# Gate LoRA: replicated tail weights and row-tiled second projection in the RWKV mixer

A Trainium2 kernel in raw Bass, reviewed for correctness before it was run.

## The reference

~~~python
import jax, jax.numpy as jnp
from jax import lax
import numpy as np
D_MODEL = 1024
BATCH = 1
SEQ = 512
DEPTH = 2
N_MIXERS = 2
CHUNK = 128
GMLP_WIDTH = D_MODEL
GMLP_GROUPS = 8
GMLP_GROUP_DIM = GMLP_WIDTH // GMLP_GROUPS
RWKV_HEAD = 64
RWKV_HEADS = D_MODEL // RWKV_HEAD
DECAY_LORA = 64
AAA_LORA = 64
MV_LORA = 32
GATE_LORA = 160
D_FF = 4 * D_MODEL
N_A = (DEPTH + 1) // 2
N_B = DEPTH // 2
N_VRES = max(N_B - 1, 0)
ALPHA = (2.0 * DEPTH) ** 0.25
BETA = (8.0 * DEPTH) ** -0.25
LN_EPS = 1e-5
GN_EPS = 64e-5
kernel_name = 'hybrid_gmlp_rwkv7_deepnorm_trunk'
def _layer_norm(x, g, b, eps):
    xf = x.astype(jnp.float32)
    mean = jnp.mean(xf, axis=-1, keepdims=True)
    var = jnp.mean(jnp.square(xf - mean), axis=-1, keepdims=True)
    y = (xf - mean) * lax.rsqrt(var + eps)
    return (y * g.astype(jnp.float32) + b.astype(jnp.float32)).astype(x.dtype)
def _gmlp_mixer(x, w_in, vn_g, vn_b, ws, bs, w_out):
    B, S, _ = x.shape
    z = jax.nn.gelu(x @ w_in, approximate=False)
    u, v = jnp.split(z, 2, axis=-1)
    v = _layer_norm(v, vn_g, vn_b, LN_EPS)
    v = v.reshape(B, S // CHUNK, CHUNK, GMLP_GROUPS, GMLP_GROUP_DIM)
    causal = jnp.tril(jnp.ones((CHUNK, CHUNK), dtype=bool))
    ws_c = jnp.where(causal[None], ws, jnp.zeros_like(ws)).astype(v.dtype)
    mixed = jnp.einsum('gts,bcsgd->bctgd', ws_c, v) + bs.T[None, None, :, :, None]
    gated = u * mixed.reshape(B, S, GMLP_WIDTH)
    return gated @ w_out
def _token_shift(x):
    return jnp.pad(x, ((0, 0), (1, 0), (0, 0)))[:, :-1, :]
def _wkv7(r, decay, k, v, kk, b):
    xs = tuple(jnp.moveaxis(t.astype(jnp.float32), 1, 0) for t in (r, decay, k, v, kk, b))
    Bsz, _, H, N = r.shape
    def step(state, inp):
        r_t, w_t, k_t, v_t, kk_t, b_t = inp
        sa = jnp.einsum('bhij,bhj->bhi', state, -kk_t)
        state = (state * w_t[:, :, None, :] + sa[..., None] * b_t[:, :, None, :]
                 + v_t[..., None] * k_t[:, :, None, :])
        y = jnp.einsum('bhij,bhj->bhi', state, r_t)
        return state, y
    s0 = jnp.zeros((Bsz, H, N, N), jnp.float32)
    _, ys = lax.scan(step, s0, xs)
    return jnp.moveaxis(ys, 0, 1)
def _rwkv7_mixer(x, v_first, mu, w_rkv, w0, w1, w2, a0, a1, a2, g1, g2,
                 k_k, k_a, r_k, gn_g, gn_b, w_o, vres):
    B, S, D = x.shape
    H, N = RWKV_HEADS, RWKV_HEAD
    xx = _token_shift(x) - x
    xr, xw, xk, xv, xa, xg = (x + xx * mu[i] for i in range(6))
    r = xr @ w_rkv[0]
    k = xk @ w_rkv[1]
    v = xv @ w_rkv[2]
    w_log = -jax.nn.softplus(-(w0 + jnp.tanh(xw @ w1) @ w2)) - 0.5
    decay = jnp.exp(-jnp.exp(w_log.astype(jnp.float32)))
    a = jax.nn.sigmoid(a0 + (xa @ a1) @ a2)
    g = jax.nn.sigmoid(xg @ g1) @ g2
    if vres is None:
        v_first = v
    else:
        v0, v1, v2 = vres
        v = v + (v_first - v) * jax.nn.sigmoid(v0 + (xv @ v1) @ v2)
    kk = (k * k_k).reshape(B, S, H, N).astype(jnp.float32)
    kk = kk / jnp.maximum(jnp.sqrt(jnp.sum(kk * kk, axis=-1, keepdims=True)), 1e-12)
    k = k * (1.0 + (a - 1.0) * k_a)
    rh = r.reshape(B, S, H, N)
    kh = k.reshape(B, S, H, N)
    vh = v.reshape(B, S, H, N)
    ah = a.reshape(B, S, H, N).astype(jnp.float32)
    y = _wkv7(rh, decay.reshape(B, S, H, N), kh, vh, kk, kk * ah)
    mean = jnp.mean(y, axis=-1, keepdims=True)
    var = jnp.mean(jnp.square(y - mean), axis=-1, keepdims=True)
    y = ((y - mean) * lax.rsqrt(var + GN_EPS)).reshape(B, S, D)
    y = (y * gn_g.astype(jnp.float32) + gn_b.astype(jnp.float32)).astype(x.dtype)
    bonus = (jnp.sum(rh * kh * r_k, axis=-1, keepdims=True) * vh).reshape(B, S, D)
    return ((y + bonus) * g) @ w_o, v_first
def setup_inputs(seed: int = 0) -> dict:
    key = jax.random.key(seed)
    ks = iter(jax.random.split(key, 40))
    def nrm(shape, scale):
        return jax.random.normal(next(ks), shape, jnp.float32) * scale
    lin = jnp.arange(D_MODEL, dtype=jnp.float32) / (D_MODEL - 1)
    ratio = jnp.arange(N_B, dtype=jnp.float32) / max(N_B - 1, 1)
    decay_speed = -7.0 + 5.0 * lin[None, :] ** (0.85 + ratio[:, None] ** 0.5)
    return {
        'x': nrm((BATCH, SEQ, D_MODEL), 1.0),
        'ln1_g': 1.0 + nrm((DEPTH, D_MODEL), 0.02),
        'ln1_b': nrm((DEPTH, D_MODEL), 0.02),
        'ln2_g': 1.0 + nrm((DEPTH, D_MODEL), 0.02),
        'ln2_b': nrm((DEPTH, D_MODEL), 0.02),
        'ffn_w1': nrm((DEPTH, D_MODEL, D_FF), D_MODEL ** -0.5),
        'ffn_w2': nrm((DEPTH, D_FF, D_MODEL), D_FF ** -0.5 * BETA),
        'gm_w_in': nrm((N_A, D_MODEL, 2 * GMLP_WIDTH), D_MODEL ** -0.5),
        'gm_vn_g': 1.0 + nrm((N_A, GMLP_WIDTH), 0.02),
        'gm_vn_b': nrm((N_A, GMLP_WIDTH), 0.02),
        'gm_ws': nrm((N_A, GMLP_GROUPS, CHUNK, CHUNK), CHUNK ** -0.5),
        'gm_bs': 1.0 + nrm((N_A, GMLP_GROUPS, CHUNK), 0.1),
        'gm_w_out': nrm((N_A, GMLP_WIDTH, D_MODEL), GMLP_WIDTH ** -0.5 * BETA),
        'rw_mu': jax.random.uniform(next(ks), (N_B, 6, D_MODEL), jnp.float32),
        'rw_w_rkv': nrm((N_B, 3, D_MODEL, D_MODEL), D_MODEL ** -0.5),
        'rw_w0': decay_speed + 0.5 + nrm((N_B, D_MODEL), 0.1),
        'rw_w1': nrm((N_B, D_MODEL, DECAY_LORA), D_MODEL ** -0.5),
        'rw_w2': nrm((N_B, DECAY_LORA, D_MODEL), 0.1 * DECAY_LORA ** -0.5),
        'rw_a0': nrm((N_B, D_MODEL), 0.1),
        'rw_a1': nrm((N_B, D_MODEL, AAA_LORA), D_MODEL ** -0.5),
        'rw_a2': nrm((N_B, AAA_LORA, D_MODEL), 0.1 * AAA_LORA ** -0.5),
        'rw_g1': nrm((N_B, D_MODEL, GATE_LORA), D_MODEL ** -0.5),
        'rw_g2': nrm((N_B, GATE_LORA, D_MODEL), GATE_LORA ** -0.5),
        'rw_k_k': 0.85 + nrm((N_B, D_MODEL), 0.05),
        'rw_k_a': 1.0 + nrm((N_B, D_MODEL), 0.05),
        'rw_r_k': -0.04 + nrm((N_B, RWKV_HEADS, RWKV_HEAD), 0.1),
        'rw_gn_g': 1.0 + nrm((N_B, D_MODEL), 0.02),
        'rw_gn_b': nrm((N_B, D_MODEL), 0.02),
        'rw_w_o': nrm((N_B, D_MODEL, D_MODEL), D_MODEL ** -0.5 * BETA),
        'rw_v0': 1.0 + nrm((N_VRES, D_MODEL), 0.1),
        'rw_v1': nrm((N_VRES, D_MODEL, MV_LORA), D_MODEL ** -0.5),
        'rw_v2': nrm((N_VRES, MV_LORA, D_MODEL), 0.1 * MV_LORA ** -0.5),
    }
def reference(x, ln1_g, ln1_b, ln2_g, ln2_b, ffn_w1, ffn_w2,
              gm_w_in, gm_vn_g, gm_vn_b, gm_ws, gm_bs, gm_w_out,
              rw_mu, rw_w_rkv, rw_w0, rw_w1, rw_w2, rw_a0, rw_a1, rw_a2,
              rw_g1, rw_g2, rw_k_k, rw_k_a, rw_r_k, rw_gn_g, rw_gn_b, rw_w_o,
              rw_v0, rw_v1, rw_v2):
    h = x
    v_first = None
    for i in range(DEPTH):
        j = i // N_MIXERS
        if i % N_MIXERS == 0:
            mix = _gmlp_mixer(h, gm_w_in[j], gm_vn_g[j], gm_vn_b[j], gm_ws[j],
                              gm_bs[j], gm_w_out[j])
        else:
            vres = None if j == 0 else (rw_v0[j - 1], rw_v1[j - 1], rw_v2[j - 1])
            mix, v_first = _rwkv7_mixer(h, v_first, rw_mu[j], rw_w_rkv[j], rw_w0[j],
                                        rw_w1[j], rw_w2[j], rw_a0[j], rw_a1[j], rw_a2[j],
                                        rw_g1[j], rw_g2[j], rw_k_k[j], rw_k_a[j],
                                        rw_r_k[j], rw_gn_g[j], rw_gn_b[j], rw_w_o[j], vres)
        h = _layer_norm(ALPHA * h + mix, ln1_g[i], ln1_b[i], LN_EPS)
        f = jnp.square(jax.nn.relu(h @ ffn_w1[i])) @ ffn_w2[i]
        h = _layer_norm(ALPHA * h + f, ln2_g[i], ln2_b[i], LN_EPS)
    return h
_drawn_inputs = setup_inputs
def setup_inputs(seed=0):
    import zlib
    import numpy as np
    out = dict(_drawn_inputs(seed))
    spreads = {}
    factors = {'gm_vn_g': 8.0,
     'gm_vn_b': 8.0,
     'rw_w1': 8.0,
     'rw_w2': 8.0,
     'rw_a0': 6.705,
     'rw_a1': 7.191,
     'rw_a2': 7.186,
     'rw_k_k': 6.154,
     'rw_k_a': 4.955,
     'rw_gn_g': 8.0,
     'rw_gn_b': 8.0}
    for name, (base, spread) in spreads.items():
        noise = np.random.default_rng([zlib.crc32(name.encode()), seed]).standard_normal(out[name].shape)
        drawn = base * np.exp(spread * noise) if base else spread * noise
        out[name] = __import__('jax').numpy.asarray(drawn.astype(out[name].dtype))
    for name, factor in factors.items():
        out[name] = (out[name] * factor).astype(out[name].dtype)
    return out
~~~

## The kernel before

This version passed the check below.

Parts that the change does not touch are left out, as marked.

~~~python
import math
from contextlib import ExitStack
import concourse.bass as bass
from concourse import mybir
P = 128
SLOTS = 4
LN_EPS = 1e-5
GN_EPS = 64e-5
BASE = 8
LEVELS = (8, 16)
Q = 32
ALU = mybir.AluOpType
ACT = mybir.ActivationFunctionType
AX = mybir.AxisListType
F32 = mybir.dt.float32
F32R = mybir.dt.float32r
class Tally:
    def __init__(self, sem):
        self.sem, self.n = sem, 0
    def inc(self, instruction):
        instruction.then_inc(self.sem, 1)
        self.n += 1
# ... lines 23 to 32 left out
def trunk(nc, x, ln1_g, ln1_b, ln2_g, ln2_b, ffn_w1, ffn_w2, gm_w_in, gm_vn_g, gm_vn_b, gm_ws, gm_bs,
          gm_w_out, rw_mu, rw_w_rkv, rw_w0, rw_w1, rw_w2, rw_a0, rw_a1, rw_a2, rw_g1, rw_g2, rw_k_k,
          rw_k_a, rw_r_k, rw_gn_g, rw_gn_b, rw_w_o, out):
    _, S, D = x.shape
    depth, _, FF = ffn_w1.shape
    GROUPS = gm_ws.shape[1]
    TT, KT, FT = S // P, D // P, FF // P
    ALPHA = (2.0 * depth) ** 0.25
    HALF = D // 2
    HEADS, N = rw_r_k.shape[1:]
    LORA, GLORA = rw_w1.shape[2], rw_g1.shape[2]
    HH = HEADS // 2
    PAIRS = HH // 2
    DECAY = -math.exp(-0.5)
    MID = P // 2
    assert (S, D, HALF) == (512, 1024, 512) and GROUPS == KT and HH * N == HALF
    def rows(w, c0=0):
        v = w.rearrange("(k p) n -> k p n", p=P)
        return lambda k: v[k, :, c0:c0 + D]
    def columns(w):
        v = w.rearrange("(k p) (f c) -> f p k c", p=P, c=P)
        return lambda f: v[f]
    stream = [("v", "rows", KT, rows(gm_w_in[0], D)), ("u", "columns", KT, columns(gm_w_in[0][:, 0:D])),
              ("gm_out", "rows", KT, rows(gm_w_out[0])),
              ("up0", "columns", FT, columns(ffn_w1[0])), ("down0", "rows", FT, rows(ffn_w2[0])),
              ("key", "rows", KT, rows(rw_w_rkv[0, 1])), ("receptance", "rows", KT, rows(rw_w_rkv[0, 0])),
              ("value", "rows", KT, rows(rw_w_rkv[0, 2])), ("rw_out", "rows", KT, rows(rw_w_o[0])),
              ("up1", "columns", FT, columns(ffn_w1[1])), ("down1", "rows", FT, rows(ffn_w2[1]))]
    KIND, COUNT = {s[0]: s[1] for s in stream}, {s[0]: s[2] for s in stream}
    row_products = [s[0] for s in stream if s[1] == "rows"]
    SLABS = sum(s[2] for s in stream)
    first_slab, first_act, at, act_at = {}, {}, 0, 0
    for name, kind, count, _ in stream:
        first_slab[name] = at
        at += count
        if kind == "rows":
            first_act[name] = act_at
            act_at += count
    with ExitStack() as ctx:
        here = [(nc.sbuf_base + 31) // 32 * 32]
        def sb(name, shape, dtype=F32, at=None):
            size = 4
            for s in shape[1:]:
                size *= s
            where = here[0] if at is None else at
            if at is None:
                here[0] += (size + 31) // 32 * 32
            place[name] = where
            return nc.alloc_sbuf_tensor_at(name, shape, dtype, offset=where)
        place = {}
        def sem(name):
            return ctx.enter_context(nc.semaphore(name))
# ... lines 85 to 89 left out
        PAD = 8
# ... lines 91 to 104 left out
        gatedT = sb("gatedT", [P, KT, S], at=place["big"] + 32768)
        ws_in = sb("ws_in", [P, GROUPS, P], at=place["big"] + 49152)
        wsT = sb("wsT", [P, GROUPS, P], at=place["big"] + 53248)
        bs_all = sb("bs_all", [P, GROUPS, P], at=place["big"] + 57344)
        cursor = [0, 0]
        def over(name, shape):
            size = 4
            for n in shape[1:]:
                size *= n
            where, cursor[0] = cursor[0], cursor[0] + (size + 31) // 32 * 32
            assert cursor[0] <= cursor[1], name
            return sb(name, shape, at=where)
        cursor[:] = place["big"] + (FT * S - 4 * D) * 4, place["gains"]
        k_k, k_a, r_k = (over(name, [P, D]) for name in ("k_k", "k_a", "r_k"))
        start = over("start", [P, 2, PAIRS, P])
        cursor[:] = place["relu"], place["relu"] + 4 * D
        keep_before = over("keep_before", [P, 2, P])
        keep_block = over("keep_block", [P, P])
        keep_near = over("keep_near", [P, Q])
        keep_level = [over(f"keep_level{b}", [P, Q]) for b in LEVELS]
        cumulate = over("cumulate", [P, P])
        cursor[:] = place["xT_hi"], place["k_k"]
        lw1 = over("lw1", [P, KT, LORA])
        la1 = over("la1", [P, KT, LORA])
        lg1 = over("lg1", [P, KT, GLORA])
        lw2 = over("lw2", [LORA + 1, D])
        la2 = over("la2", [LORA + 1, D])
        lg2 = over("lg2", [P, D])
        lg2b = over("lg2b", [GLORA - P, D])
        assert cursor[0] <= place["big"]
        low_w = over("low_w", [LORA + 1, S])
        low_a = over("low_a", [LORA + 1, S])
        low_g = over("low_g", [P, S])
        low_gb = over("low_gb", [GLORA - P, S])
        xxT = over("xxT", [P, KT, S])
        lora_mix = over("lora_mix", [P, 2, 3, S])
        mix = over("mix", [P, SLOTS, S])
        stage = over("stage", [P, 2, D])
        cursor[:] = place["xT_hi"], place["k_k"]
        early = over("early", [P, 2, 4, HALF])
        late = over("late", [P, 3, 2, HALF])
        SIG, AA, KK, RR = range(4)
        GG, VV = range(2)
        tok_ar = over("tok_ar", [P, 2, HALF])
        tok_bk = over("tok_bk", [P, 3, 2, HALF])
        A_, R_, B_, K_ = range(4)
        turned4 = over("turned4", [P, 2, PAIRS, 4, P])
        kkn, scratch, k_gain = (over(name, [P, HALF]) for name in ("kkn", "scratch", "k_gain"))
        block_n = over("block_n", [P, HH, BASE])
        xs, y_square, rk, bonus_v = (over(name, [P, HALF]) for name in ("xs", "y_square", "rk", "bonus_v"))
        yc = over("yc", [P, 2, HALF])
        cursor[:] = place["raw"] + D * 4, place["x_tok"]
        gram = over("gram", [P, 2, HH, 4, P])
        B_A, B_R, K_A, K_R = range(4)
        inverse = over("inverse", [P, 2, HH, 2 * Q])
        diag, in_block, grown, grown_t, left = (over(name, [P, HH, Q]) for name in
                                                ("diag", "in_block", "grown", "grown_t", "left"))
        level_m = [over(f"level_m{b}", [P, HH, Q]) for b in LEVELS]
        block_inv = over("block_inv", [P, HH, BASE])
        terms = over("terms", [P, HH, BASE, BASE])
        spread = over("spread", [P, BASE, HH, BASE])
        us, p_mid, p_inv, p_prev = (over(name, [P, HALF]) for name in ("us", "p_mid", "p_inv", "p_prev"))
        k_rest = over("k_rest", [P, D])
        assert cursor[0] <= cursor[1] - TT * D * 4
# ... lines 169 to 179 left out
        SQ, NORM, RNORM, YSUM, YVAR, YSTD, YR, BONUS = range(8)
        proj = nc.dram_tensor("proj", (6, TT, P, D), F32, kind="Internal").ap()
        bank = [ctx.enter_context(nc.psum_tensor(f"bank{b}", [P, S], F32)) for b in range(8)]
# ... lines 183 to 196 left out
        stored = sem("stored")
        lora_in, rw_in, gn_in = sem("lora_in"), sem("rw_in"), sem("gn_in")
        lora_mixed, lora_used, lora_summed, low_ready = sem("lora_mixed"), sem("lora_used"), sem("lora_summed"), sem("low_ready")
        bank_projected, proj_read = sem("bank_projected"), sem("proj_read")
        stage_out = [sem("stage_out0"), sem("stage_out1")]
        x_mixed, ones_ready, masks_ready = sem("x_mixed"), sem("ones_ready"), sem("masks_ready")
# ... lines 203 to 226 left out
        STEPS = 2 * TT
        CUM, HALVES, X_BANK, U_BANK, Y_BANK, LEVEL, ROWS = 4, 5, 2, 3, 7, 0, 1
        GRAM = (2, 3, 5, 6)
        TURN_BANK = (0, 1, 4, 5, 6, 0, 1, 7)
        def quadrant(m):
            return slice(Q * m, Q * (m + 1))
        def steps(iteration):
            for i in range(STEPS):
                iteration(Step(i), Step(i - 1) if i else None, Step(i + 1) if i + 1 < STEPS else None,
                          Step(i - 2) if i > 1 else None)
        block = ctx.enter_context(nc.Block())
        @block.sync
        def _(sp):
            def load(name, source, i, j):
                n0 = first_slab[name]
                if n0 + j >= SLOTS or not isinstance(i, int) or i > 0:
                    sp.wait_ge(w_lo_ready, i * SLOTS + (n0 + j - SLOTS + 1))
                dst = raw[:, j, :]
                if KIND[name] == "columns":
                    dst = dst.rearrange("p (k c) -> p k c", c=P)
                sp.dma_start(dst, source(i * SLOTS + j)).then_inc(raw_in[j], 16)
            def load_early(t, half):
                sp.dma_start(early[:, half, :, :],
                             proj[0:4, t, :, half * HALF:(half + 1) * HALF].rearrange("u p n -> p u n")
                             ).then_inc(early_in[half], 16)
            def load_late(step):
                t, half = step // 2, step % 2
                sp.dma_start(late[:, step % 3, :, :],
                             proj[4:6, t, :, half * HALF:(half + 1) * HALF].rearrange("u p n -> p u n")
                             ).then_inc(late_in[step % 3], 16)
            for name, _, count, source in stream:
                if count == KT:
                    for i in range(count // SLOTS):
# ... lines 260 to 282 left out
                        if (name, i) == ("v", 0):
                            sp.dma_start(ws_in[:], gm_ws[0].rearrange("g t s -> t g s")).then_inc(ws_arrived, 16)
                            sp.dma_start(mu_rows[:], rw_mu[0].rearrange("m (k p) -> (m k) p", p=P)).then_inc(mu_in, 16)
                            sp.dma_start(bs_all[:], gm_bs.partition_broadcast(P).rearrange("p a g t -> p (a g) t")
                                         ).then_inc(bs_arrived, 16)
                            for half, vector in enumerate((gm_vn_g, gm_vn_b)):
                                sp.dma_start(gains[:, half, :], vector.partition_broadcast(P).rearrange("p a n -> p (a n)")
                                             ).then_inc(gains_in, 16)
                        if (name, i) == ("key", 0):
                            sp.wait_ge(slab_used, first_slab["key"])
                            for row, vector in ((k_k, rw_k_k), (k_a, rw_k_a),
                                                (r_k, rw_r_k.rearrange("a h n -> a (h n)"))):
                                sp.dma_start(row[:], vector.partition_broadcast(P).rearrange("p a n -> p (a n)")
                                             ).then_inc(rw_in, 16)
                            sp.wait_ge(x_ready, 2 * TT)
                            for g, vector in enumerate((rw_gn_g, rw_gn_b)):
                                sp.dma_start(gn[:, g, :], vector.partition_broadcast(P).rearrange("p a n -> p (a n)")
                                             ).then_inc(gn_in, 16)
                else:
                    for j in range(SLOTS):
                        load(name, source, 0, j)
                    if name == "down0":
                        sp.wait_ge(slab_used, first_slab["down0"])
                        small_loads = ((lw1[:], rw_w1[0].rearrange("(k p) n -> p k n", p=P)),
                                       (la1[:], rw_a1[0].rearrange("(k p) n -> p k n", p=P)),
                                       (lg1[:], rw_g1[0].rearrange("(k p) n -> p k n", p=P)),
                                       (lw2[0:LORA, :], rw_w2[0]), (lw2[LORA:LORA + 1, :], rw_w0),
                                       (la2[0:LORA, :], rw_a2[0]), (la2[LORA:LORA + 1, :], rw_a0),
                                       (lg2[:], rw_g2[0, 0:P]), (lg2b[:], rw_g2[0, P:GLORA]))
                        for i in range(1, count // SLOTS):
                            for j in range(SLOTS):
                                load(name, source, i, j)
                            for dst, small_source in small_loads[2 * (i - 1):2 * i]:
                                sp.dma_start(dst, small_source).then_inc(lora_in, 16)
                    else:
                        with sp.Fori(1, count // SLOTS) as i:
                            for j in range(SLOTS):
                                load(name, source, i, j)
            for t in range(TT):
                sp.wait_ge(x_ready, 3 * TT + t + 1)
                sp.dma_start(out[0, t * P:(t + 1) * P, :], x_tok[:, t, :]).then_inc(stored, 16)
            sp.wait_ge(stored, 16 * TT)
        @block.gpsimd
        def _(pool):
            nc.gpsimd.memset(ident[:], 0.0).then_inc(pool_done, 1)
            pool.wait_ge(pool_done, 1)
            nc.gpsimd.affine_select(out=ident[:], in_=ident[:], compare_op=ALU.not_equal, fill=1.0, base=0,
                                    pattern=[[-1, P]], channel_multiplier=1).then_inc(ident_ready, 1)
            def low_weights(i, j):
                pool.wait_ge(w_hi_ready, i * SLOTS + (j + 1))
                nc.gpsimd.tensor_tensor(w_lo[:, j, :], raw[:, j, :], w_hi[:, j, :].bitcast(F32),
                                        ALU.subtract).then_inc(w_lo_ready, 1)
            def low_groups(first, end):
                with pool.Fori(first, end) as i:
                    for j in range(SLOTS):
                        low_weights(i, j)
            for j in range(SLOTS):
# ... lines 340 to 397 left out
            def scale_k(n):
                now, gain = early[:, n.half], k_a[:, n.half * HALF:(n.half + 1) * HALF]
                def link(k, instruction):
                    instruction.then_inc(k_linked, 1)
                    pool.wait_ge(k_linked, n.nth(2, k) + (1 if n.i else 0))
                pool.wait_ge(early_in[n.half], n.loaded())
                link(1, nc.gpsimd.tensor_tensor(k_gain[:], now[:, AA, :], gain, ALU.mult))
# ... lines 405 to 461 left out
        def _(act):
            def load_gains(q, g, b):
                act.wait_ge(x_ready if q > 1 else v_ready, max(q - 1, 1) * TT)
                nc.scalar.dma_start(gains[:, 0, :], g.partition_broadcast(P).rearrange("p a n -> p (a n)")
                                    ).then_inc(gains_in, 16)
# ... lines 467 to 474 left out
            AHEAD = 2
# ... lines 476 to 501 left out
            def next_weights(name, count):
                for j in range(AHEAD, SLOTS):
                    ahead(count // SLOTS - 1, j, first_slab[name])
            def turned(times, t, rounded=False):
                for h in range(2):
                    b = 2 * t + h
# ... lines 508 to 512 left out
            def std_of(norm, t):
                act.wait_ge(var_ready, norm * TT + t + 1)
                nc.scalar.activation(std[:], mean_var[:, 1:2], ACT.Sqrt).then_inc(std_ready, 1)
            def finish_norm(name, count, norm, times, rounded=False):
                last = count // SLOTS - 1
                for t in range(TT):
# ... lines 519 to 538 left out
            for t in range(TT):
                if t < TT - 1:
                    act.wait_ge(tile_summed, t + 1)
                else:
                    next_weights("v", KT)
                    act.wait_ge(slab_used, first_slab["u"])
                for h in range(2):
                    nc.scalar.activation(v_tok[:, t, h * HALF:(h + 1) * HALF], bank[2 * t + h][:], ACT.Gelu
                                         ).then_inc(v_read, 1)
            for f in range(KT):
# ... lines 549 to 567 left out
            row_product("gm_out", KT, lambda k: gatedT[:, k, :], lambda k: act.wait_ge(gated, 2 * k + 2), begun=2)
            finish_norm("gm_out", KT, 1, 1, True)
            def mlp(layer):
                n0 = first_slab[f"up{layer}"]
                def up_body(i, j, further=True):
                    act.wait_ge(slab_used, i * SLOTS + (n0 + j + 1))
                    if layer or not (isinstance(i, int) and i == 0 and j < 2):
                        act.wait_ge(squared, i * SLOTS + (FT * layer + j + 1))
                    nc.scalar.activation(relu[:, j % 2, :], bank[j][:], ACT.Relu).then_inc(bank_read, 1)
                    if further:
                        round_weights(i, j + SLOTS, n0)
                with act.Fori(0, FT // SLOTS - 1) as i:
                    for j in range(SLOTS):
                        up_body(i, j)
                for j in range(SLOTS):
                    up_body(FT // SLOTS - 1, j, j < AHEAD)
                    if j < 2:
                        nc.scalar.activation(a_hi[:, j, :], big[:, j, :], ACT.Copy).then_inc(a_hi_ready, 1)
                act.wait_ge(squared, FT * (layer + 1) + 2)
                row_product(f"down{layer}", FT, lambda k: big[:, k, :], begun=2)
            load_gains(2, ln2_g[0:1], ln2_b[0:1])
            mlp(0)
            finish_norm("down0", FT, 2, 2)
            act.wait_ge(lora_summed, 1)
            nc.scalar.activation(low_w[0:LORA, :], bank[4][0:LORA, :], ACT.Tanh).then_inc(low_ready, 1)
            nc.scalar.activation(low_a[0:LORA, :], bank[5][P - LORA:P, :], ACT.Copy).then_inc(low_ready, 1)
            nc.scalar.activation(low_g[:], bank[6][:], ACT.Sigmoid).then_inc(low_ready, 1)
            nc.scalar.activation(low_gb[:], bank[7][0:GLORA - P, :], ACT.Sigmoid).then_inc(low_ready, 1)
            def projected(u, t, function, weights=None):
                z = u * TT + t
                if z >= 2:
                    act.wait_ge(stage_out[z % 2], 16 * (z // 2))
                for h in range(2):
                    nc.scalar.activation(stage[:, z % 2, h * HALF:(h + 1) * HALF], bank[2 * t + h][:], function
                                         ).then_inc(proj_read, 1)
                act.wait_ge(proj_read, 2 * z + 2)
                nc.scalar.dma_start(proj[(SIG, AA, 4 + GG, KK, RR, 4 + VV)[u], t], stage[:, z % 2, :]).then_inc(stage_out[z % 2], 16)
            def square_kk(n):
                act.wait_ge(kk_scaled, n.nth(1, 1))
                nc.scalar.activation(scratch[:], kkn[:], ACT.Square).then_inc(kk_squared, 1)
            def norm_of(n):
                act.wait_ge(ss_ready, n.nth(1, 1))
                nc.scalar.activation(small[:, NORM, :], small[:, SQ, :], ACT.Sqrt).then_inc(norm_ready, 1)
            products = ("key", "receptance", "value")
            def left_operand(u, k):
                act.wait_ge(x_mixed, u * KT + k + 1)
                nc.scalar.activation(a_hi[:, k % SLOTS, :], mix[:, k % SLOTS, :], ACT.Copy).then_inc(a_hi_ready, 1)
            for u, function in enumerate((ACT.Sigmoid, ACT.Sigmoid, ACT.Copy)):
                for t in range(TT):
                    if (u, t) == (2, 0):
                        left_operand(0, 0)
                    act.wait_ge(bank_projected, TT * u + t + 1)
                    projected(u, t, function)
            for u, name in enumerate(products):
                n0 = first_slab[name]
                for k in range(KT):
# ... lines 624 to 632 left out
                for t in range(TT):
                    if t < TT - 1:
                        act.wait_ge(tile_summed, row_products.index(name) * (TT - 1) + t + 1)
                    else:
                        if name != "value":
                            next_weights(name, KT)
# ... lines 639 to 656 left out
            TOP, BOTTOM = slice(0, MID), slice(MID, P)
# ... lines 658 to 807 left out
        def _(dve):
# ... lines 809 to 828 left out
            def normalise(y, var_before, result, between=None):
# ... lines 830 to 841 left out
                nc.vector.scalar_tensor_tensor(y, y, rstd[:, 0:1], gains[:, 1, :],
                                               ALU.mult, ALU.add).then_inc(result, 1)
            def residual_norm(name, which, times, split=True):
                dve.wait_ge(gains_in, 32 * (which + 2))
                product = row_products.index(name)
# ... lines 847 to 929 left out
            R_MIX, W_MIX, K_MIX, V_MIX, A_MIX, G_MIX = range(6)
            def mix_into(dst, k, m):
                return nc.vector.scalar_tensor_tensor(dst, xxT[:, k, :], mu[:, m, k:k + 1], xT[:, k, PAD:],
                                                      ALU.mult, ALU.add)
            for k in range(KT):
                dve.wait_ge(xT_ready, 3 * 2 * TT - (1 if k < KT // 2 else 0))
                then(nc.vector.tensor_tensor(xxT[:, k, :], xT[:, k, PAD - 1:PAD - 1 + S], xT[:, k, PAD:],
                                             ALU.subtract))
# ... lines 938 to 941 left out
            then(nc.vector.memset(low_w[LORA:LORA + 1, :], 1.0))
            nc.vector.memset(low_a[LORA:LORA + 1, :], 1.0).then_inc(ones_ready, 1)
            for u, (name, which) in enumerate((("key", K_MIX), ("receptance", R_MIX), ("value", V_MIX))):
                m0 = first_act[name]
# ... lines 946 to 1036 left out
            LINKS = 1 + 2 * (BASE - 1) + 2
            def link(q, k, instruction):
                instruction.then_inc(base_linked, 1)
                dve.wait_ge(base_linked, q.nth(LINKS + len(LEVELS), k))
            def mask_grams(n):
                for k in range(2 * PAIRS):
# ... lines 1043 to 1157 left out
        def _(pe):
# ... lines 1159 to 1161 left out
            def row_tile(j, t, start, stop):
# ... lines 1163 to 1169 left out
                return last
            def row_product(name, count, turning=None, bank_free=None, split_turns=False,
                            first_tiles=range(TT), begun=False):
                n0, m0 = first_slab[name], first_act[name]
# ... lines 1174 to 1202 left out
                if turning is not None and not split_turns:
                    for t in range(2, TT):
                        turn_x(turning, t)
            def column_slab(i, j, n0, tokens=slice(0, S), used=True):
                pe.wait_ge(w_hi_ready, i * SLOTS + (n0 + j + 1))
                pe.wait_ge(w_lo_ready, i * SLOTS + (n0 + j + 1))
                for k in range(KT):
                    col = slice(k * P, (k + 1) * P)
                    dst = bank[j][:, tokens]
                    nc.tensor.matmul(dst, w_hi[:, j, col], xT_hi[:, k, tokens], start=k == 0, stop=False)
                    nc.tensor.matmul(dst, w_hi[:, j, col], xT_lo[:, k, tokens], start=False, stop=False)
                    last = nc.tensor.matmul(dst, w_lo[:, j, col], xT_hi[:, k, tokens], start=False,
                                            stop=k == KT - 1)
                if used:
# ... lines 1217 to 1232 left out
            def mix_tokens(g):
# ... lines 1234 to 1238 left out
                for c in range(TT):
                    last = nc.tensor.matmul(bank[4 + g % 4][:, c * P:(c + 1) * P], v_tok[:, c, g * P:(g + 1) * P],
                                            wsT[:, g, :], start=True, stop=True)
                last.then_inc(mixed, 1)
            for f in range(KT):
                if f < 4:
                    pe.wait_ge(v_read, f + 1)
                else:
                    pe.wait_ge(bank_read, f - 3)
                column_slab(f // SLOTS, f % SLOTS, first_slab["u"])
# ... lines 1249 to 1260 left out
            def gelu_or_gate_read(t):
                if t < 2:
                    pe.wait_ge(bank_read, KT - 4 + 2 * t + 2)
                else:
                    pe.wait_ge(gated, 2 * (GROUPS - 8 + 2 * t + 1) + 1)
            row_product("gm_out", KT, 0, split_turns=True, bank_free=gelu_or_gate_read)
            def mlp(layer, norms, splits, up_before, turning):
                n0 = first_slab[f"up{layer}"]
                pe.wait_ge(xT_split, splits + TT)
                for f in range(SLOTS):
                    column_slab(0, f, n0, slice(0, 2 * P), False)
                    if f in (1, 2):
                        turn_x(norms, f + 1)
                pe.wait_ge(xT_split, splits + 2 * TT)
                for f in range(SLOTS):
                    column_slab(0, f, n0, slice(2 * P, S))
                with pe.Fori(1, FT // SLOTS) as i:
                    for j in range(SLOTS):
                        pe.wait_ge(bank_read, i * SLOTS + (up_before + j - SLOTS + 1))
                        column_slab(i, j, n0)
                def relu_read(t):
                    if t < 2:
                        pe.wait_ge(bank_read, up_before + FT - 4 + 2 * t + 2)
                row_product(f"down{layer}", FT, turning, first_tiles=(2, 3, 0, 1), bank_free=relu_read)
            mlp(0, 0, 2 * TT, KT, 1)
            pe.wait_ge(xT_ready, 3 * 2 * TT)
            pe.wait_ge(lora_in, 16 * 9)
            for k in range(KT):
                for m, products in enumerate((((4, lw1[:, k, :]),), ((5, la1[:, k, :]),),
                                              ((6, lg1[:, k, 0:P]), (7, lg1[:, k, P:GLORA])))):
                    pe.wait_ge(lora_mixed, 3 * k + m + 1)
                    for b, w in products:
                        out_rows = slice(P - LORA, P) if b == 5 else slice(0, w.shape[1])
                        last = nc.tensor.matmul(bank[b][out_rows, :], w, lora_mix[:, k % 2, m, :],
                                                start=k == 0, stop=k == KT - 1)
                if k < KT - 1:
                    last.then_inc(lora_used, 1)
                else:
                    last.then_inc(lora_summed, 1)
            pe.wait_ge(ones_ready, 1)
            pe.wait_ge(low_ready, 1)
            for u, terms in enumerate((((low_w, lw2),), ((low_a, la2),), ((low_g, lg2), (low_gb, lg2b)))):
                for t in range(TT):
                    if (u, t) == (0, 2):
                        pe.wait_ge(low_ready, 4)
                    for h in range(2):
                        if u:
                            pe.wait_ge(proj_read, 8 * (u - 1) + 2 * t + h + 1)
                        for n, (a, w) in enumerate(terms):
                            last = nc.tensor.matmul(bank[2 * t + h][:], a[:, t * P:(t + 1) * P],
                                                    w[:, h * HALF:(h + 1) * HALF], start=n == 0,
                                                    stop=n == len(terms) - 1)
                    last.then_inc(bank_projected, 1)
            for u, name in enumerate(("key", "receptance", "value")):
                row_product(name, KT, None, lambda t: pe.wait_ge(proj_read, 8 * (u + 2) + 2 * t + 2))
            pe.wait_ge(masks_ready, 1)
            def head(ap, h):
                return ap[:, h * N:(h + 1) * N]
            def log_decays(n):
                sig = early[:, n.half, SIG, :]
                pe.wait_ge(early_in[n.half], n.loaded())
                if n.i:
                    pe.wait_ge(gram_ready, n.nth(HH, 0))
                nc.tensor.matmul(bank[CUM][:], cumulate[:], sig, start=True, stop=True)
                for p in range(PAIRS):
                    last = nc.tensor.matmul(bank[HALVES][:, 2 * p:2 * p + 2], sig[:, p * P:(p + 1) * P],
                                            halves[:], start=True, stop=True)
                last.then_inc(cum_summed, 1)
            def turn_ab(n):
                pe.wait_ge(tok_ready, n.nth(4, 2))
                for p in range(PAIRS):
                    c = slice(p * P, (p + 1) * P)
                    for a, source in ((A_, tok_ar[:, A_, c]), (B_, tok_bk[:, n.i % 3, 0, c])):
                        nc.tensor.transpose(bank[GRAM[p]][:, a * P:(a + 1) * P], source, ident[:])
            def turn_rk(n):
                pe.wait_ge(tok_ready, n.nth(4, 4))
                for p in range(PAIRS):
                    c = slice(p * P, (p + 1) * P)
                    for a, source in ((R_, tok_ar[:, R_, c]), (K_, tok_bk[:, n.i % 3, 1, c])):
                        last = nc.tensor.transpose(bank[GRAM[p]][:, a * P:(a + 1) * P], source, ident[:])
                    last.then_inc(turned_summed, 1)
            def interactions(n, g):
                for p in range(PAIRS):
                    for e in range(2):
                        b = p // 2 * 2 + e
                        if g:
                            pe.wait_ge(gram_ready, n.nth(HH, b + 1))
                        else:
                            pe.wait_ge(turned_ready, n.nth(PAIRS, max(b, p) + 1))
                        r = slice(e * N, (e + 1) * N)
                        last = nc.tensor.matmul(bank[GRAM[b]][:, p % 2 * 2 * P:(p % 2 + 1) * 2 * P],
                                                turned4[r, n.half, p, (B_, K_)[g], :],
                                                turned4[r, n.half, p, 0:2, :].rearrange("p a t -> p (a t)"),
                                                start=True, stop=True)
                        if p % 2:
                            last.then_inc(gram_summed, 1)
            def replicate(q):
# ... lines 1358 to 1360 left out
                nc.tensor.matmul(bank[ROWS][:], keep_block[:], spread[:].rearrange("p j h c -> p (j h c)"),
                                 start=True, stop=True).then_inc(replicated, 1)
            def small_blocks(out, a, b):
                for h in range(HH):
                    for m in range(P // Q):
                        last = nc.tensor.matmul(out[quadrant(m), h * Q:(h + 1) * Q], a[quadrant(m), h, :],
                                                b[quadrant(m), h, :], start=True, stop=True)
                return last
            def level_left(q, level):
                if level == 0:
                    pe.wait_ge(base_ready, q.nth(1, 1))
                    pe.wait_ge(corner_ready, q.nth(2, 0))
                else:
                    pe.wait_ge(level_grown, q.nth(2, level))
                pe.wait_ge(level_ready, q.nth(2, level + 1))
# ... lines 1376 to 1379 left out
            def corner_left(q):
                pe.wait_ge(level_grown, q.nth(2, 2))
                for h in range(HH):
                    for m in (0, 2):
                        last = nc.tensor.matmul(bank[LEVEL][quadrant(m + 1), h * Q:(h + 1) * Q],
                                                gram[quadrant(m), q.half, h, B_A, quadrant(m + 1)],
                                                grown_t[quadrant(m), h, :], start=True, stop=True)
                last.then_inc(level_summed, 1)
            def corner_right(q):
                pe.wait_ge(left_ready, q.nth(3, 3))
                for h in range(HH):
                    for m in (0, 2):
                        last = nc.tensor.matmul(bank[LEVEL][quadrant(m), (HH + h) * Q:(HH + h + 1) * Q],
                                                left[quadrant(m + 1), h, :], grown[quadrant(m + 1), h, :],
                                                start=True, stop=True)
                last.then_inc(level_summed, 1)
            TOP, BOTTOM = slice(0, MID), slice(MID, P)
# ... lines 1397 to 1463 left out
            def iteration(q, s, n, before):
# ... lines 1465 to 1489 left out
                if n:
                    interactions(n, 0)
                    interactions(n, 1)
            pe.wait_ge(proj_read, 8 * 5 + 6)
            log_decays(Step(0))
            pe.wait_ge(proj_read, 8 * 6)
            pe.wait_ge(zeroed, 1)
            turn_ab(Step(0))
# ... lines 1498 to 1536 left out
            for j in range(SLOTS):
                row_tile(j, TT - 1, j == 0, False).then_inc(slab_used, 1)
            row_product("rw_out", KT, 2, split_turns=True, begun=True)
            mlp(1, 2, 4 * TT, KT + FT, None)
_INS = ["x", "ln1_g", "ln1_b", "ln2_g", "ln2_b", "ffn_w1", "ffn_w2", "gm_w_in", "gm_vn_g", "gm_vn_b", "gm_ws",
        "gm_bs", "gm_w_out", "rw_mu", "rw_w_rkv", "rw_w0", "rw_w1", "rw_w2", "rw_a0", "rw_a1", "rw_a2", "rw_g1",
        "rw_g2", "rw_k_k", "rw_k_a", "rw_r_k", "rw_gn_g", "rw_gn_b", "rw_w_o"]
def kernel(**inputs):
# ... lines 1545 to 1549 left out
    for name in _INS:
        a = np.ascontiguousarray(inputs[name])
        arrays[f"in_{name}"] = a
        args.append(nc.dram_tensor(f"in_{name}", a.shape, mybir.dt.from_np(a.dtype), kind="ExternalInput").ap())
    out = nc.dram_tensor("out_0", inputs["x"].shape, F32, kind="ExternalOutput").ap()
# ... lines 1555 to 1558 left out
~~~

## The change

The gate LoRA has 160 hidden columns, so 32 are left over after a full 128-row contraction, and each output bank used to pay for a separate 32-row matmul on the first row strip of the array. The change loads the 32 leftover columns of `rw_g1` four times side by side, so that one full-width matmul leaves four copies of the leftover hidden rows in bank 7, one per 32-partition strip. The matching rows of `rw_g2` are loaded four times down the partitions. The tail terms of four output banks can then be issued as four row tiles in different strips of the array, which can overlap.

~~~diff
--- before.py
+++ after.py
@@ -125,18 +125,21 @@
         cumulate = over("cumulate", [P, P])
         cursor[:] = place["xT_hi"], place["k_k"]
         lw1 = over("lw1", [P, KT, LORA])
         la1 = over("la1", [P, KT, LORA])
-        lg1 = over("lg1", [P, KT, GLORA])
+        REST = GLORA - P
+        COPIES = P // REST
+        lg1 = over("lg1", [P, KT, P])
+        lg1b = over("lg1b", [P, KT, COPIES, REST])
         lw2 = over("lw2", [LORA + 1, D])
         la2 = over("la2", [LORA + 1, D])
         lg2 = over("lg2", [P, D])
-        lg2b = over("lg2b", [GLORA - P, D])
+        lg2b = over("lg2b", [P, D])
         assert cursor[0] <= place["big"]
         low_w = over("low_w", [LORA + 1, S])
         low_a = over("low_a", [LORA + 1, S])
         low_g = over("low_g", [P, S])
-        low_gb = over("low_gb", [GLORA - P, S])
+        low_gb = over("low_gb", [P, S])
         xxT = over("xxT", [P, KT, S])
         lora_mix = over("lora_mix", [P, 2, 3, S])
         mix = over("mix", [P, SLOTS, S])
         stage = over("stage", [P, 2, D])
@@ -304,16 +307,19 @@
                     if name == "down0":
                         sp.wait_ge(slab_used, first_slab["down0"])
                         small_loads = ((lw1[:], rw_w1[0].rearrange("(k p) n -> p k n", p=P)),
                                        (la1[:], rw_a1[0].rearrange("(k p) n -> p k n", p=P)),
-                                       (lg1[:], rw_g1[0].rearrange("(k p) n -> p k n", p=P)),
+                                       (lg1[:], rw_g1[0, :, 0:P].rearrange("(k p) n -> p k n", p=P)),
                                        (lw2[0:LORA, :], rw_w2[0]), (lw2[LORA:LORA + 1, :], rw_w0),
                                        (la2[0:LORA, :], rw_a2[0]), (la2[LORA:LORA + 1, :], rw_a0),
-                                       (lg2[:], rw_g2[0, 0:P]), (lg2b[:], rw_g2[0, P:GLORA]))
+                                       (lg2[:], rw_g2[0, 0:P]),
+                                       *((lg1b[:, :, c, :], rw_g1[0, :, P:GLORA].rearrange("(k p) n -> p k n", p=P))
+                                         for c in range(COPIES)),
+                                       *((lg2b[c * REST:(c + 1) * REST, :], rw_g2[0, P:GLORA]) for c in range(COPIES)))
                         for i in range(1, count // SLOTS):
                             for j in range(SLOTS):
                                 load(name, source, i, j)
-                            for dst, small_source in small_loads[2 * (i - 1):2 * i]:
+                            for dst, small_source in small_loads[3 * (i - 1):3 * i]:
                                 sp.dma_start(dst, small_source).then_inc(lora_in, 16)
                     else:
                         with sp.Fori(1, count // SLOTS) as i:
                             for j in range(SLOTS):
@@ -591,9 +597,9 @@
             act.wait_ge(lora_summed, 1)
             nc.scalar.activation(low_w[0:LORA, :], bank[4][0:LORA, :], ACT.Tanh).then_inc(low_ready, 1)
             nc.scalar.activation(low_a[0:LORA, :], bank[5][P - LORA:P, :], ACT.Copy).then_inc(low_ready, 1)
             nc.scalar.activation(low_g[:], bank[6][:], ACT.Sigmoid).then_inc(low_ready, 1)
-            nc.scalar.activation(low_gb[:], bank[7][0:GLORA - P, :], ACT.Sigmoid).then_inc(low_ready, 1)
+            nc.scalar.activation(low_gb[:], bank[7][:], ACT.Sigmoid).then_inc(low_ready, 1)
             def projected(u, t, function, weights=None):
                 z = u * TT + t
                 if z >= 2:
                     act.wait_ge(stage_out[z % 2], 16 * (z // 2))
@@ -1283,35 +1289,44 @@
                         pe.wait_ge(bank_read, up_before + FT - 4 + 2 * t + 2)
                 row_product(f"down{layer}", FT, turning, first_tiles=(2, 3, 0, 1), bank_free=relu_read)
             mlp(0, 0, 2 * TT, KT, 1)
             pe.wait_ge(xT_ready, 3 * 2 * TT)
-            pe.wait_ge(lora_in, 16 * 9)
+            pe.wait_ge(lora_in, 16 * (8 + 2 * COPIES))
             for k in range(KT):
-                for m, products in enumerate((((4, lw1[:, k, :]),), ((5, la1[:, k, :]),),
-                                              ((6, lg1[:, k, 0:P]), (7, lg1[:, k, P:GLORA])))):
+                for m, products in enumerate((((4, lw1[:, k, :], slice(0, LORA)),), ((5, la1[:, k, :], slice(P - LORA, P)),),
+                                              ((6, lg1[:, k, :], slice(0, P)),
+                                               (7, lg1b[:, k, :, :].rearrange("p c n -> p (c n)"), slice(0, P))))):
                     pe.wait_ge(lora_mixed, 3 * k + m + 1)
-                    for b, w in products:
-                        out_rows = slice(P - LORA, P) if b == 5 else slice(0, w.shape[1])
+                    for b, w, out_rows in products:
                         last = nc.tensor.matmul(bank[b][out_rows, :], w, lora_mix[:, k % 2, m, :],
                                                 start=k == 0, stop=k == KT - 1)
                 if k < KT - 1:
                     last.then_inc(lora_used, 1)
                 else:
                     last.then_inc(lora_summed, 1)
             pe.wait_ge(ones_ready, 1)
             pe.wait_ge(low_ready, 1)
-            for u, terms in enumerate((((low_w, lw2),), ((low_a, la2),), ((low_g, lg2), (low_gb, lg2b)))):
+            def projection(u, a, w, b, rows, start, stop):
+                t, h = b // 2, b % 2
+                return nc.tensor.matmul(bank[b][:], a[rows, t * P:(t + 1) * P], w[rows, h * HALF:(h + 1) * HALF],
+                                        start=start, stop=stop)
+            for u, (a, w) in enumerate(((low_w, lw2), (low_a, la2))):
                 for t in range(TT):
                     if (u, t) == (0, 2):
                         pe.wait_ge(low_ready, 4)
-                    for h in range(2):
+                    for b in (2 * t, 2 * t + 1):
                         if u:
-                            pe.wait_ge(proj_read, 8 * (u - 1) + 2 * t + h + 1)
-                        for n, (a, w) in enumerate(terms):
-                            last = nc.tensor.matmul(bank[2 * t + h][:], a[:, t * P:(t + 1) * P],
-                                                    w[:, h * HALF:(h + 1) * HALF], start=n == 0,
-                                                    stop=n == len(terms) - 1)
+                            pe.wait_ge(proj_read, b + 1)
+                        last = projection(u, a, w, b, slice(0, LORA + 1), True, True)
                     last.then_inc(bank_projected, 1)
+            for t in range(0, TT, 2):
+                for b in range(2 * t, 2 * t + COPIES):
+                    pe.wait_ge(proj_read, 8 + b + 1)
+                    projection(2, low_g, lg2, b, slice(0, P), True, False)
+                for c in range(COPIES):
+                    last = projection(2, low_gb, lg2b, 2 * t + c, slice(c * REST, (c + 1) * REST), False, True)
+                    if c % 2:
+                        last.then_inc(bank_projected, 1)
             for u, name in enumerate(("key", "receptance", "value")):
                 row_product(name, KT, None, lambda t: pe.wait_ge(proj_read, 8 * (u + 2) + 2 * t + 2))
             pe.wait_ge(masks_ready, 1)
             def head(ap, h):
~~~

## The check

The check is the build for the chip, then a run in the instruction-level simulator with its race detector on. The run must end, and the outputs must be finite and agree with the reference within bounds. The ways it can end:

A. it passes
B. a data race: two accesses to the same memory (SBUF, PSUM or DRAM) that nothing orders, a PSUM bank conflict among them
C. a semaphore race: a wait that different increments can meet, or an increment or clear that is not ordered with a wait and can change what the wait sees
D. deadlock or hang: instructions wait on each other for ever, whether the build finds the cycle, the simulator stops, or the run times out
E. NaN or inf turns up in an output or on the way
F. wrong values: finite, but they differ from the reference by more than the check allows
G. a read of memory that was never written or still holds another tile's data, or an access out of bounds
H. the build refuses the kernel: no space, an operand or instruction that the hardware rules do not allow, or a check of the builder such as low-precision accumulation
I. the chip stops the program with an error

## The review, before the run

The numbers are KT = 8, TT = 4, `REST` = 32, `COPIES` = 4.

**Space and layout (largest side effect).** The weights take 2·2048 + 6·4096 = 28672 bytes from `xT_hi`. `xT_hi` holds 16384 bytes. The old 25600 already passed `assert cursor[0] <= place["big"]`, so `xT_lo` very likely sits between `xT_hi` and `big`, giving 32768. The four `low_*` rows, `xxT`, `lora_mix`, `mix` and `stage` add 53248, ending at 81920. The limit `k_k` is at `big` + 49152, which is 81920 in that layout. The `<=` holds with nothing to spare.

**Moved aliases.** Every buffer from `lg1b` onward shifts under the recurrence buffers, so old orderings must still cover the new overlaps.
- The loads end 4096 bytes below `big`. They come after `sp.wait_ge(slab_used, first_slab["down0"])`, when the up product has finished with `xT_hi` and `xT_lo`.
- `early` and `late` cover only LoRA weights. Those DMAs need `proj` rows stored after the key, receptance or value products, which follow all LoRA matmuls on PE.
- `tok_ar` and `tok_bk` cover `low_*` and `xxT`. `turned4` still covers `xxT` up to its last slab, as before.
- `k_gain` falls on `mix` slot 0, where it used to touch slots 1 and 2. Slot 0's last use (k = 4) precedes theirs.
- `rk` newly covers `mix` slot 3. It already overlapped `stage[0]`, whose final store follows every read of `mix`.
- `yc[0]` newly touches `stage[0]` besides `stage[1]`. `rk` and `bonus_v` already needed the final `stage[0]` store finished. The natural carrier is the `late` load, since Y needs V, but that SP wait is in omitted lines. This place deserves the least trust.

**Load count.** There are eight single loads plus 2·4 copies, so 16. Slices `3 * (i - 1):3 * i` for i = 1..7 cover 21. PE waits for `16 * (8 + 2 * COPIES)` = 256, the full total, so no partial count can satisfy it.

**Indices.** `lg1b[:, :, c, :]` is [128, 8, 32], matching its source. The merge `p c n -> p (c n)` is contiguous. Bank 7 row 32c+n holds hidden column 128+n, and `lg2b` row 32c+n holds `rw_g2` row 128+n. Each output bank gets exactly one copy, so nothing is counted four times.

**Uninitialised reads.** The first product now writes all 128 rows of bank 7. `bank[7][:]` is read after `lora_summed`, and four DMAs fill all of `lg2b`. PE's `low_ready` ≥ 4 precedes any use of `low_g` or `low_gb`.

**PSUM.** For `low_a`, the wait `b + 1` equals the old 2t+h+1. For the gate, `8 + b + 1` equals the old expression at u = 2. Each bank is opened with `start=True` by the `low_g` term and closed by one tail term. The interleaved groups are in different banks, so no `start` clears another group's bits. The four row tiles also write four different banks, which avoids the same-bank row-tile collision described in the Trainium skill, "PSUM — Partial Sum Buffer". Start partitions 0/32/64/96 with K = 32 are legal, and `small_blocks` already uses all four quadrants.

**Semaphores and progress.** `bank_projected` gets 8 from the first two projections, then one at c = 1 and c = 3 of both groups, reaching 12. The increment at c = 1 follows the matmuls of both banks of tile t. Matmuls complete in program order, as the Trainium skill states in "TensorE: Matmul & The Clock Gate". ACT waits for `TT * u + t + 1` up to 12. The gate groups need `proj_read` up to 12 and then 16, all produced from the second projection, whose counts PE has already posted. There is no cycle.

**Scope and numerics.** `rows` is only a parameter inside `projection`, and `stream` was built earlier. The arithmetic stays fp32 with the same terms in the same order.

Chances: A 88%, B 4%, C 1%, D 1%, E 1%, F 1%, G 1%, H 3%, I 0%.

Forecast: A

## The result

The version passed the check. It also gave the right result on a Trainium2 chip.

## An earlier try

An earlier version of this change failed with a semaphore race:

~~~text
SemaphoreRace: PE (I-5888) waits for semaphore $136 lora_in >= 240, which can be met by SP (I-279) (incremented it to 80), SP (I-280) (incremented it to 96), SP (I-289) (incremented it to 112), SP (I-290) (incremented it to 128), SP (I-291) (incremented it to 144), SP (I-300) (incremented it to 160), SP (I-301) (incremented it to 176), SP (I-302) (incremented it to 192), SP (I-311) (incremented it to 208), SP (I-312) (incremented it to 224), SP (I-313) (incremented it to 240) and also by SP (I-280) (incremented it to 96), SP (I-289) (incremented it to 112), SP (I-290) (incremented it to 128), SP (I-291) (incremented it to 144), SP (I-300) (incremented it to 160), SP (I-301) (incremented it to 176), SP (I-302) (incremented it to 192), SP (I-311) (incremented it to 208), SP (I-312) (incremented it to 224), SP (I-313) (incremented it to 240), SP (I-322) (incremented it to 256): on hardware the wait may pass after either.
~~~

From that version to this one:

~~~diff
--- before.py
+++ after.py
@@ -1284,19 +1284,19 @@
                     for j in range(SLOTS):
                         pe.wait_ge(bank_read, i * SLOTS + (up_before + j - SLOTS + 1))
                         column_slab(i, j, n0)
                 def relu_read(t):
                     if t < 2:
                         pe.wait_ge(bank_read, up_before + FT - 4 + 2 * t + 2)
                 row_product(f"down{layer}", FT, turning, first_tiles=(2, 3, 0, 1), bank_free=relu_read)
             mlp(0, 0, 2 * TT, KT, 1)
             pe.wait_ge(xT_ready, 3 * 2 * TT)
-            pe.wait_ge(lora_in, 16 * (7 + 2 * COPIES))
+            pe.wait_ge(lora_in, 16 * (8 + 2 * COPIES))
             for k in range(KT):
                 for m, products in enumerate((((4, lw1[:, k, :], slice(0, LORA)),), ((5, la1[:, k, :], slice(P - LORA, P)),),
                                               ((6, lg1[:, k, :], slice(0, P)),
                                                (7, lg1b[:, k, :, :].rearrange("p c n -> p (c n)"), slice(0, P))))):
                     pe.wait_ge(lora_mixed, 3 * k + m + 1)
                     for b, w, out_rows in products:
                         last = nc.tensor.matmul(bank[b][out_rows, :], w, lora_mix[:, k % 2, m, :],
                                                 start=k == 0, stop=k == KT - 1)
                 if k < KT - 1:
~~~

## Which parts matter

Each of these was run through the same check:

- the change without its part at lines 315 to 595 (from `for dst, small_source in small_loads[2 * (i - 1):2 * i]:`) of the kernel before: was refused by the build ("AssertionError: activation partition size mismatch: AP[0] has 128 partitions, AP[1] has 32 partitions /   line 1570, in kernel: trunk(nc, *args, out) /   line 467, in trunk: @block.scalar")
- the change without its part at lines 1287 to 1293 (from `pe.wait_ge(lora_in, 16 * 9)`) of the kernel before: was refused by the build ("IndexError: slice (Some(128), Some(160), None) for dimension 2 is out of range [0, 128] for [128, 8, 128] /   line 1570, in kernel: trunk(nc, *args, out) /   line 1163, in trunk: @block.tensor")
- the change without its part at lines 1302 to 1314 (from `for u, terms in enumerate((((low_w, lw2),), ((low_a, la2),), ((low_g, `) of the kernel before: gave wrong values ("output 0 (1, 512, 1024): relative error 6.469e-01 (under 2e-2 is asked for); farthest at (0, 457, 375): 1.9356166124343872 for -1.6926919221878052")

## Why

**The load count.** `small_loads` now holds eight single loads and 2·4 copies, 16 DMAs in all. PE waits once, with `pe.wait_ge(lora_in, 16 * (8 + 2 * COPIES))`, for 256, the full total. The earlier try had `7 + 2 * COPIES`, so 240 of 256, and failed. More than one set of increments could meet that wait. The tool lists one set that lacks the increment to 256 and another that has it but lacks the increment to 80. A count of 240 does not say which load is missing, so a matmul could have run on weights that had not landed. Changing 7 to 8 is the only difference to the version that passed.

**Issuing all 16.** The slice `small_loads[3 * (i - 1):3 * i]` over i = 1..7 covers 21 entries. The old slice of two would have issued 14, or 224, and a wait for 256 could not be met. That case was not run. The run without that part also kept the old 32-row `low_gb` activation, and the build refused it over 128 against 32 partitions before any count mattered.

**One copy per bank.** Bank 7 holds the leftover hidden rows four times, and `lg2b` holds the matching rows of `rw_g2` four times. The result is right only if each output bank contracts one strip, `slice(c * REST, (c + 1) * REST)`. The run that kept the old loop contracted all 128 rows through `a[:, t * P:(t + 1) * P]`, which adds the tail four times. It gave a relative error of 6.469e-01.

**First product.** The narrow `lg1` must go with the new matmul operands. The run that kept `lg1[:, k, P:GLORA]` was refused with an IndexError. The merged `lg1b` view makes bank 7 fully written before `nc.scalar.activation(low_gb[:], bank[7][:], ACT.Sigmoid)` reads it, after `lora_summed`.

**Output banks.** Each `low_g` matmul opens its bank with `True, False` after `pe.wait_ge(proj_read, 8 + b + 1)`, and one tail matmul closes it with `False, True`. The four open groups lie in four banks, so no `start` touches another group. A wait without `b` would let PE overwrite a bank that ACT had not yet copied (not run).

**Signals to ACT.** `if c % 2` posts `bank_projected` after banks 2t and 2t+1, then after 2t+2 and 2t+3. That gives four increments on top of eight, and ACT's last wait is for 12. In PE's order all eight increments of the first two projections come before the gate groups, so the `proj_read` values that the groups need do not depend on the groups.

**Overlaid memory.** The loads grow from 25600 to 28672 bytes, and the buffers from `lw2` to `stage` move by 3072. The build accepted `assert cursor[0] <= cursor[1]`, and the race detector raised nothing on the new overlaps, among them `yc` with `stage[0]`.

**Not settled.** The allocations around `xT_hi` and several waits of the recurrence are left out above. Which line orders `yc` against the last store from `stage[0]` is therefore not shown. No run isolates that overlap.

## On a chip

The version also gave the right result on a Trainium2 chip, so correctness there rests on that run. Neither that run nor the simulator pass, as reported, shows whether the four row tiles really overlap or save time. That they may run side by side, and that row tiles must not write one bank at once, rests on the Trainium skill, "TensorE: Matmul & The Clock Gate" and "PSUM — Partial Sum Buffer"; the code uses four banks.

## The review in hindsight

The forecast of A was right. The deciding step was the load count: "PE waits for `16 * (8 + 2 * COPIES)` = 256, the full total, so no partial count can satisfy it." The earlier try failed on exactly that count, one DMA short.

The check that "Each output bank gets exactly one copy, so nothing is counted four times" also proved to be a real condition, since the run with the old second-projection loop broke it and gave wrong values.

The place named as least trustworthy, `yc[0]` over `stage[0]`, raised no report. The review said openly that the ordering wait was in omitted lines. The statement that the layout fits with "nothing to spare" rests on an inferred position of `xT_lo`; the passing build confirms the fit but not the margin.

## What to carry to other kernels

When a change adds or splits DMAs that share one semaphore, recount the list and make the wait equal to the full total; one DMA short can be a race, because more than one set of completions can then meet the wait. Check too that the loop slice that issues the list covers all of it. When operands are replicated for row tiling, check that each output contracts exactly one copy, because a full-height contraction over the copies builds and runs but multiplies that term.
